# A change to a kernel

A Trainium2 kernel in raw Bass. Each change is traced through the code before it is run; then its result is given, and at the end why.

## The inputs

From the reference program:

~~~python
D_MODEL = 1024
BATCH = 1
SEQ = 512
DEPTH = 4
N_MIXERS = 3
N_FOX_LAYERS = (DEPTH + 2) // 3
N_GLA_LAYERS = (DEPTH + 1) // 3
N_GDN_LAYERS = DEPTH // 3
RMS_EPS = 1e-6
FOX_HEADS = 8
FOX_HEAD_DIM = D_MODEL // FOX_HEADS
FOX_WIDTH = FOX_HEADS * FOX_HEAD_DIM
FOX_BLOCK = 128
FOX_FGATE_BIAS = 3.0
FOX_IN_DIM = 4 * FOX_WIDTH + FOX_HEADS
GLA_HEADS = 4
GLA_KEY_DIM = D_MODEL // 2 // GLA_HEADS
GLA_VAL_DIM = D_MODEL // GLA_HEADS
GLA_WIDTH = GLA_HEADS * GLA_VAL_DIM
GLA_RANK = 16
GLA_TAU = 16.0
GLA_CHUNK = 64
GLA_IN_DIM = 2 * GLA_HEADS * GLA_KEY_DIM + 2 * GLA_WIDTH + GLA_RANK
GDN_QK_HEADS = 4
GDN_V_HEADS = 8
GDN_HEAD_DIM = D_MODEL // GDN_V_HEADS
GDN_WIDTH = GDN_V_HEADS * GDN_HEAD_DIM
GDN_CONV = 4
GDN_CHUNK = 64
GDN_CONV_DIM = 2 * GDN_QK_HEADS * GDN_HEAD_DIM + GDN_WIDTH
GDN_IN_DIM = GDN_CONV_DIM + GDN_WIDTH + 2 * GDN_V_HEADS
DEPTH_2 = 2
CHUNK = 64
Q_BLOCK = 128
N_MIXERS_2 = 2
ATTN_HEADS = 8
ATTN_HEAD_DIM = 64
ROPE_DIM = ATTN_HEAD_DIM // 4
def setup_inputs(seed=0):
    out = dict(first_inputs(seed))
    for name, value in second_inputs(seed + 1).items():
        if name != "x":
            out[name + "_2"] = value
    return out
def setup_inputs(seed=0):
    import zlib
    import numpy as np
    out = dict(_drawn_inputs(seed))
    spreads = {}
    factors = {'fox_q_gain': 8.0,
     'fox_k_gain': 8.0,
     'gla_o_gain': 3.705,
     'gdn_o_gain': 5.068,
     'attn_lambda_q1_2': 171.264,
     'attn_lambda_q2_2': 8.0,
     'attn_lambda_k2_2': 8.0,
     'attn_subln_g_2': 126.862,
     'attn_lambda_k1_2': 8.0}
    for name, (base, spread) in spreads.items():
        noise = np.random.default_rng([zlib.crc32(name.encode()), seed]).standard_normal(out[name].shape)
        drawn = base * np.exp(spread * noise) if base else spread * noise
        out[name] = jnp.asarray(drawn.astype(out[name].dtype))
    for name, factor in factors.items():
        out[name] = (out[name] * factor).astype(out[name].dtype)
    return out
~~~

## The kernel

This version passes the check below. Parts that the changes do not touch are left out, as marked.

~~~python
from contextlib import ExitStack
import concourse.bass as bass
import numpy as np
from concourse import mybir
F32 = mybir.dt.float32
F32R = mybir.dt.float32r
BF16 = mybir.dt.bfloat16
ALU = mybir.AluOpType
ACT = mybir.ActivationFunctionType
AX = mybir.AxisListType.X
P = 128
SEQ = 512
D = 1024
TT = SEQ // P
KT = D // P
COLS = 512
HALF = 4
D_FF = 2816
FT = D_FF // P
FOX_HEADS = 8
GLA_HEADS = 4
GLA_RANK = 16
GDN_QK = 4
GDN_V = 8
ATTN_HEADS = 8
CHUNK = 64
RMS_EPS = 1e-6
# ... lines 28 to 34 left out
DVE_STEPS = (1, 4, 7, 9, 11, 14, 17)
LAST_STEP = 17
# ... lines 37 to 42 stand in the diff
    steps = []
    for c in range(2, 16):
# ... lines 45 to 49 left out
def staggered():
    for n in range((TT + 1) * TURNS + TURNS // 2):
        for g in range(2):
            at = n - g * (TURNS // 2)
# ... lines 54 to 66 left out
def block_masks():
    row, col = np.arange(P)[:, None], np.arange(P)[None, :]
# ... lines 69 to 72 left out
def plan(layers):
    stages = []
    at = dict(pair=0, full=0, filled=0, act=0, dve=0, gated=0, small=0, loads=0, rms=0, roots=0,
              squares=0, norms=0, added=0, mixer={})
    def stage(kind, pairs=0, panels=0, full=0, filled=0, act=0, dve=0, gated=0,
              small=0, loads=0, rms=0, roots=0, squares=0, norms=0, added=0, **more):
        st = dict(kind=kind, panels=panels, n_full=full, n_act=act, n_dve=dve, **{k: at[k] for k in at if k != "mixer"})
        st.update(more)
        st["nth"] = at["mixer"].get(kind, 0)
        at["mixer"][kind] = st["nth"] + 1
        before = stages[-1] if stages else None
        st["free0"] = (st["act"], st["dve"])
        if before and before["kind"] in ("project", "ffn_up") and kind in ("project", "ffn_up", "join"):
            st["free0"] = (st["act"] - before["n_act"] // before["panels"], st["dve"] - before["n_dve"] // before["panels"])
        st["after_fill"] = [s["kind"] for s in stages if s["kind"] not in ("prep", "loads")][-1:] in (["fill"], ["join"])
        st["mixer"] = [s["kind"] for s in stages if s["kind"] not in ("prep", "loads")][-1:] in (
            [["fox"], ["gla"], ["gdn"], ["attn"]])
        earlier = [s["norm"] for s in stages if "norm" in s]
        st["source"] = "xn" if earlier[-1:] == ["rms"] else "x"
        stages.append(st)
        for key, n in (("pair", pairs), ("full", full), ("filled", filled), ("act", act), ("dve", dve),
                       ("gated", gated), ("small", small), ("loads", loads), ("rms", rms),
                       ("roots", roots), ("squares", squares), ("norms", norms), ("added", added)):
            at[key] += n
    def fill(norm, which=0):
        stage("fill", filled=8, dve=8, norm=norm, which=which, rms=int(norm == "rms"),
              roots=TT * (norm != "plain"), last=False)
    def join(weights, layer, keep, norm, which, last=False):
# ... lines 101 to 103 left out
        stage("join", fox=n_fox + 1 if weights.startswith("fox") else 0, pairs=len(slots) // 2, full=2 * TT - 1, filled=0 if last else 8, dve=0 if last else 8,
              weights=weights, layer=layer, keep=keep, norm=norm, which=which, rms=int(norm == "rms"),
              roots=TT * (norm != "plain"), added=2 * TT, slots=slots, last=last, up=weights.startswith("ffn"))
# ... lines 107 to 112 left out
    def project(weights, layer, col, panels, rows, by, to, gated=0, sides=()):
        stage("project", pairs=panels, panels=panels, full=3 * panels, weights=weights, layer=layer, col=col,
              rows=rows, by=by, to=to, sides=sides, nth_layer=0, act=4 * panels * (by == "act"), dve=4 * panels * (by == "dve"), gated=gated)
    n_fox = n_ffn = 0
    loads(0)
    for n, name in enumerate(layers):
        if n == 0:
            fill("plain" if name == "attn" else "rms", n)
        if name == "fox":
            stage("prep", layer_kind="fox", layer=n_fox, small=1)
            stage("fox", layer=n_fox, pairs=8, full=24, gated=KT, roots=8)
            loads(n + 1)
            mixed(n, "fox_w_out", n_fox)
            n_fox += 1
# ... lines 127 to 135 stand in the diff
            stage("prep", layer_kind="gdn", layer=0, small=1)
            project("gdn_w_in", 0, 0, 4, False, "dve", "conv", sides=(None, "gdn logits", "gdn turned", "gdn sums"))
            project("gdn_w_in", 0, 2 * D, 2, False, "act", "silu D")
            stage("gdn", gated=KT, squares=16, norms=2, roots=2)
# ... lines 140 to 161 left out
def six_mixer_stack(nc, t, out):
# ... lines 163 to 165 left out
    with ctx:
        base = -(-nc.sbuf_base // 64) * 64
        KB = 1024
        def sb(name, offset_kb, shape, dt=F32):
            return nc.alloc_sbuf_tensor_at(name, shape, dt, offset=base + int(offset_kb * KB))
        raw = sb("weights_raw", 0, [P, 2, HALF, COLS])
        w_hi = sb("weights_high", 16, [P, 2, HALF, COLS], F32R)
        w_lo = sb("weights_low", 32, [P, 2, HALF, COLS], F32R)
        x = sb("x", 48, [P, TT, D])
        xt_hi = sb("xt_high", 64, [P, KT, SEQ], F32R)
        xt_lo = sb("xt_low", 80, [P, KT, SEQ], F32R)
        buf_a = sb("A", 96, [P, 8, SEQ])
        buf_b = sb("B", 112, [P, 8, SEQ])
        buf_c = sb("C", 128, [P, 8, SEQ])
        buf_d = sb("D", 144, [P, 8, SEQ])
# ... lines 181 to 205 left out
        cols = sb("columns", C0 + 4.5, [P, 96])
# ... lines 207 to 214 left out
        squares = sb("squares", 72, [P, 2, SEQ])
# ... lines 216 to 223 left out
        low_rank = sb("gate_low_rank", 160, [P, SEQ])
        resets = sb("chunk_resets", 162, [P, SEQ])
        gate_abs = sb("gate_absolute", 164, [P, 2, SEQ])
# ... lines 227 to 235 stand in the diff
        key_rows = sb("key_rows", 64, [P, TT, GDN_QK * P])
# ... lines 237 to 244 left out
        u_rows = buf_c[:].rearrange("p (t c) (a n) -> p t (c a) n", t=TT, n=P)
# ... lines 246 to 249 left out
        selector = sb("row_selector", 192, [P, 16, P])
# ... lines 251 to 257 left out
        head_squares = sb("head_squares", 152, [P, 2, SEQ])
        head_norms = sb("head_norms", 156, [P, 4, 8])
        fox_selector = sb("fox_row_selector", 192, [P, FOX_HEADS, P], F32R)
        cum_split = sb("cumulated_high_and_low", 196, [P, SEQ], F32R)
        gated = sb("gated", 72, [P, SEQ])
        norm_r = sb("norm_reciprocals", 74, [P, SEQ])
        norm_u = sb("norm_mean_squares", 76, [P, SEQ])
        norm_t = sb("norm_newton", 78, [P, SEQ])
        gated_2 = sb("gated_second", 78, [P, SEQ])
        bank = [ctx.enter_context(nc.psum_tensor(f"bank{n}", [P, SEQ], F32)) for n in range(8)]
        def sem(name):
            return ctx.enter_context(nc.semaphore(name))
        w_loaded = [sem("even_slot_loaded"), sem("odd_slot_loaded")]
        w_high = sem("slot_high_done")
        w_split = sem("slot_split")
        w_used = [sem("even_slot_used"), sem("odd_slot_used")]
        bank_full = sem("bank_full")
        fill_full = sem("fill_bank_full")
        act_freed = sem("banks_freed_by_act")
        dve_freed = sem("banks_freed_by_dve")
# ... lines 278 to 297 left out
        squares_done = sem("squares_done")
# ... lines 299 to 302 left out
        fox = {n: sem("fox_" + n) for n in (
            "consts", "logits", "log", "cum_rows", "cum_split", "squares", "sums", "rows", "rows_turned", "q_taken", "k_taken",
            "v_taken", "z_taken", "silu", "scores", "exps", "normed", "max", "turned", "turned_used", "out_full",
            "out_taken")}
        diff = {n: sem("attn_" + n) for n in (
            "selector", "lam_in", "lam_out", "scores", "max", "exps", "mixed", "turned", "turned_used", "out_full",
            "out_taken", "spread")}
# ... lines 310 to 316 stand in the diff
        solve = {n: [sem(f"gdn_{n}_{g}") for g in range(2)] for n in (
            "build_full", "differences", "decays", "lower", "late", "full", "act", "dve", "kbg", "ws", "v_new", "update",
            "state", "out_full", "out_free")}
        def solved(eng, g, tt, n, also=("act", "dve")):
# ... lines 321 to 329 left out
        def prep_loads(st):
            kind, layer = st["layer_kind"], st["layer"]
# ... lines 332 to 355 left out
        def gated_tile(st, h):
            if st["kind"] == "project":
                return gated_conv
            if st["kind"] == "fox":
                return fox_gated[:, h % 2]
            return gated if h % 2 == 0 else gated_2
        def wait_all(eng, *needs):
            for _, v in needs:
                if not isinstance(v, int):
                    eng.compute_val(v)
# ... lines 366 to 368 left out
        def wait_bank(eng, st, j, b):
            if b < 3:
                eng.wait_ge(bank_full, st["full"] + 3 * j + b + 1)
            else:
                eng.wait_ge(w_used[1], st["pair"] + j + 1)
        block = ctx.enter_context(nc.Block())
        @block.sync
        def _(sp):
            for tt in range(TT):
                sp.dma_start(x[:, tt], t["x"][0, tt * P:tt * P + P]).then_inc(x_loaded[tt], 16)
            def load_slot(pair, odd, parts):
                if not (isinstance(pair, int) and pair == 0):
                    sp.wait_ge(w_split, 8 * pair - 4 + 4 * odd)
                for dst, src in parts:
                    sp.dma_start(raw[:, odd][dst], src).then_inc(w_loaded[odd], 16)
            for st in stages:
                if st["kind"] == "project":
# ... lines 386 to 392 left out
                    panel(st["pair"], slice(st["col"], st["col"] + COLS))
                    if st["panels"] > 2:
                        with sp.Fori(1, st["panels"]) as j:
# ... lines 396 to 404 stand in the diff
                                 w[:, HALF * odd + 2 * m:HALF * odd + 2 * m + 2, col:col + COLS]) for m in range(2)])
                if st["kind"] == "ffn_up":
                    half = COLS // 2
# ... lines 408 to 464 left out
        def _(pe):
# ... lines 466 to 470 left out
            def three(out_ap, left, right, first, last):
                lh, ll = left
                rh, rl = right
                pe.matmul(out_ap, lh, rh, start=first, stop=False)
                pe.matmul(out_ap, lh, rl, start=False, stop=False)
                return pe.matmul(out_ap, ll, rh, start=False, stop=last)
            def side(st, name, four):
                last = bank[4 * four + 3]
# ... lines 479 to 481 left out
                if name == "gdn turned":
                    pe.wait_ge(gdn["rows"], 1)
                    for tt in range(TT):
                        ins = pe.transpose(last[:, 2 * GDN_V * tt:2 * GDN_V * (tt + 1)],
# ... lines 486 to 497 stand in the diff
                    pe.matmul(columns[:, 0:32], chunk_tri[:], small[:, 0], start=True, stop=True)
# ... lines 499 to 601 left out
            def turn_rows(nth, src, tt):
                pe.wait_ge(rows_ready, TT * nth + tt + 1)
                for g in range(2):
                    for k in range(4):
                        kt = 4 * g + k
                        ins = pe.transpose(bank[2 * tt + g][:, k * P:k * P + P], src[:, tt, kt * P:kt * P + P], ident[:])
                    ins.then_inc(fill_full, 1)
            def small_logits(st, dst):
                pe.wait_ge(small_split, st["small"])
                for kt in range(KT):
                    for v in (xt_hi, xt_lo):
# ... lines 613 to 618 stand in the diff
                    ins = pe.matmul(dst[0:n_rows], pick[:, 15 - row:15 - row + n_rows], squares[:, k % 2],
                                    start=k == 0, stop=k == len(rows) - 1)
                    ins.then_inc(squares_used, 1)
            def spread(st, n, counter, freed, n_rows, dst):
                if n >= 4:
                    pe.wait_ge(gated_raw, st["gated"] + freed(n))
                pe.matmul(dst[:], selector[0:n_rows, n], norm_r[0:n_rows], start=True, stop=True).then_inc(counter, 1)
            for st in stages:
                kind, nth = st["kind"], st["nth"]
                if kind == "fill":
                    for tt in range(2):
                        turn_rows(st["filled"] // 8, xn if st["norm"] == "rms" else x, tt)
                if kind == "project":
# ... lines 632 to 634 left out
                if kind == "join":
                    slots, n_slots = st["slots"], len(st["slots"])
                    hi, lo = (h_hi, h_lo) if st["up"] else (g_hi, g_lo)
                    def slot_is_split(n):
                        k0, k = slots[n]
                        if st["up"]:
                            pe.wait_ge(h_low, FT * st["layer"] + k0 + k)
                        else:
                            pe.wait_ge(gated_low, st["gated"] - KT + k0 + k)
                    def add_slot(n, b, opens=False):
# ... lines 645 to 648 left out
                        for j, m in order:
                            if opens:
                                pe.wait_ge(w_split, 8 * (st["pair"] + n // 2) + 4 * (n % 2) + 2 * m + j + 1)
                            first, last = n == 0 and m == 0, n == n_slots - 1 and m == k - 1
# ... lines 653 to 691 left out
                if kind == "fox":
                    def rows_pair(p, half):
                        at, tiles = 8 * (st["pair"] + p), (2 * half, 2 * half + 1)
                        for odd in range(2):
                            for b in tiles:
# ... lines 697 to 702 left out
                                for k in range(HALF):
                                    if b == 0:
                                        pe.wait_ge(w_split, at + 4 * odd + k + 1)
                                    kt = HALF * odd + k
# ... lines 707 to 725 left out
                    def chunk(c, odd):
# ... lines 727 to 730 left out
                        elif not odd:
# ... lines 732 to 750 stand in the diff
                            pe.wait_ge(fox["exps"], 32 * nth + n - 2)
                        dst, keys = bank[2 + n % 3], (i + 1) * P
                        pe.matmul(dst[:, 0:keys], q_t[:, h, i * P:i * P + P], k_t[:, h, 0:keys], start=True, stop=False)
# ... lines 754 to 806 left out
                if kind == "attn":
# ... lines 808 to 828 left out
                    def weigh_values(h):
# ... lines 830 to 835 left out
                        ins.then_inc(diff["out_full"], 1)
# ... lines 837 to 846 left out
                    norm_sums(st, list(range(8)), 8, bank[2])
                    pe.wait_ge(diff["selector"], 1)
                    pe.wait_ge(rows_r, st["norms"] + 1)
# ... lines 850 to 862 stand in the diff
                        if tt >= 2:
                            pe.wait_ge(gla["inner"], tt - 1)
                        for h in range(GLA_HEADS):
                            ins = pe.matmul(bank[2 + tt % 2][:, h * P:h * P + P], buf_b[:, 4 + h, tt * P:tt * P + P],
                                            buf_b[:, h, tt * P:tt * P + P], start=True, stop=True)
                        ins.then_inc(gla["inner_full"], 1)
                    inside(0)
                    pe.wait_ge(gla["keys_rows"], TT)
                    for tt in range(TT):
                        if tt + 1 < TT:
                            inside(tt + 1)
                        pe.wait_ge(gla["inner"], tt + 1)
                        if tt:
                            pe.wait_ge(gla["out_taken"], 2 * tt)
                        for h in range(GLA_HEADS):
                            for m in range(2):
                                at = (h % 2) * 256 + m * P
# ... lines 880 to 882 left out
                        for half in range(2):
                            c = 2 * tt + half
                            rows = slice(CHUNK * half, CHUNK * half + CHUNK)
                            if c:
                                pe.wait_ge(gla["state"], c)
                            for h in range(GLA_HEADS if c else 0):
                                for m in range(2):
                                    at = (h % 2) * 256 + m * P + CHUNK * half
# ... lines 891 to 895 left out
                                if half == 1 and h % 2 == 1:
                                    ins.then_inc(gla["out_full"], 1)
                            if c < 7:
                                for h in range(GLA_HEADS):
                                    ins = pe.matmul(bank[6 + h // 2][:, (h % 2) * 256:(h % 2) * 256 + 256],
                                                    k_rows[rows, tt, h * P:h * P + P],
# ... lines 902 to 912 stand in the diff
                    norm_sums(st, list(range(8)), 8, bank[1])
                    pe.wait_ge(rows_r, st["norms"] + 1)
                    for n in range(8):
                        if n >= 2:
                            pe.wait_ge(gdn["qk_ready"], n - 1)
                        pe.matmul(bank[4 + n % 2][:], selector[0:8, n], norm_r[0:8], start=True, stop=True)\
                            .then_inc(gdn["spread"], 1)
                    pe.wait_ge(gdn["qk_ready"], 8)
                    for tt in range(TT):
                        if tt >= 2:
                            pe.wait_ge(gdn["keys_rows"], tt - 1)
# ... lines 924 to 936 left out
                    def build(tt, g):
# ... lines 938 to 940 left out
                        at = slice(tt * P, tt * P + P)
# ... lines 942 to 1027 left out
                    def write_state(c, g):
                        tt, rows = c // 2, slice(CHUNK * (c % 2), CHUNK * (c % 2) + CHUNK)
                        pe.wait_ge(solve["v_new"][g], c + 1)
                        if c < 2 * TT - 1:
# ... lines 1032 to 1034 left out
                            ins.then_inc(solve["update"][g], 1)
# ... lines 1036 to 1039 left out
                        if c % 2:
                            ins.then_inc(solve["out_full"][g], 1)
                    for tt, g, turn in staggered():
                        if tt < TT and turn == 0:
                            build(tt, g)
                        if tt < TT and turn >= BUILD_TURNS:
                            solve_step(tt, g, turn - BUILD_TURNS + 1)
                        if tt and turn in RECURRENCE_TURNS:
                            part = RECURRENCE_TURNS.index(turn)
                            (write_state if part % 2 else read_state)(2 * (tt - 1) + part // 2, g)
                    norm_sums(st, list(range(8)), 8, bank[0], base=8)
                    pe.wait_ge(rows_r, st["norms"] + 2)
                    for h in range(GDN_V):
                        spread(st, h, gdn["norm_spread"], lambda n: n - 3, 8, bank[4 + h % 4])
        @block.scalar
        def _(act):
            steps = [0]
            def link(ins):
                steps[0] += 1
                ins.then_inc(act_step, 1)
                act.wait_ge(act_step, steps[0])
            def load_norm(norm, which):
                vectors = [(norm_w, "norm_w")] if norm == "rms" else [(norm_w, norm + "_g_2"), (norm_b, norm + "_b_2")]
                for dst, name in vectors:
                    act.dma_start(dst[:], across(t[name][which])).then_inc(rows_loaded, 16)
            def load_vectors(st):
                if st["gated"]:
                    act.wait_ge(gated_low, st["gated"])
                for dst, src in prep_loads(st):
                    with nc.allow_non_contiguous_dma(reason="a few kilobytes of small vectors"):
                        act.dma_start(dst, src).then_inc(mixer_loaded, 16)
            def weights_high(pair, odd):
                if isinstance(pair, int) and pair >= n_pairs:
                    return
                used = [] if isinstance(pair, int) and pair == 0 else [(w_used[odd], pair)]
                wait_all(act, (w_loaded[odd], 32 * (pair + 1)), *used)
                act.activation(w_hi[:, odd], raw[:, odd], ACT.Copy).then_inc(w_high, 1)
            def high(st, h):
                if st["kind"] == "project":
                    act.wait_ge(dve_freed, st["dve"] + h + 1)
                else:
                    act.wait_ge(gated_raw, st["gated"] + h + 1)
                act.activation(g_hi[:, h], gated_tile(st, h)[:], ACT.Copy).then_inc(gated_high, 1)
            def root(st, n, ap):
                act.wait_ge(root_in, st["roots"] + n + 1)
                act.activation(ap, ap, ACT.Sqrt).then_inc(root_out, 1)
# ... lines 1086 to 1092 stand in the diff
                    act.activation(o, src, ACT.Square).then_inc(squares_done, 1)
            def behind(st, n):
                if st["to"] == "gate G":
                    high(st, n)
                else:
                    act.wait_ge(dve_freed, st["dve"] + n + 1)
# ... lines 1099 to 1106 stand in the diff
                    act.wait_ge(gla["sums"], h + 1)
                    act.activation(decayed[:, h], gate_log[:, h % 2], ACT.Exp, scale=1 / 16.0)\
# ... lines 1109 to 1123 left out
            for st in stages:
# ... lines 1125 to 1294 left out
                if kind == "attn":
# ... lines 1296 to 1316 left out
                    def take_out(h):
                        act.wait_ge(diff["out_full"], h + 1)
                        act.activation(buf_d[:, h], bank[7][:], ACT.Copy).then_inc(diff["out_taken"], 1)
# ... lines 1320 to 1325 left out
                            take_out(n // TT - 1)
                    take_pair(n_all - 1)
                    take_out(ATTN_HEADS - 1)
                    act.wait_ge(diff["out_taken"], ATTN_HEADS)
                    square_tiles(st, [buf_d[:, h] for h in range(ATTN_HEADS)])
                    root(st, 0, norm_t[0:8])
# ... lines 1332 to 1352 stand in the diff
                    square_tiles(st, [buf_a[:, n] for n in range(8)])
                    root(st, 0, norm_t[0:8])
                    for tt in range(TT):
                        act.wait_ge(gdn["keys_full"], tt + 1)
                        act.activation(key_rows[:, tt], bank[6 + tt % 2][:], ACT.Copy).then_inc(gdn["keys_rows"], 1)
                    def decays(tt, g):
# ... lines 1359 to 1366 left out
                    def take_step(tt, g, n):
                        four = slice(4 * g, 4 * g + 4)
                        act.wait_ge(solve["full"][g], LAST_STEP * tt + n)
                        if n == 2:
                            act.wait_ge(solve["late"][g], tt + 1)
                        dst = {1: x2, 2: x3, 3: x4, 5: x1, 6: x2, 8: x3, 10: x4, 11: x1, 12: x3, 13: x4, 15: x1,
# ... lines 1373 to 1375 left out
                    for tt, g, turn in staggered():
# ... lines 1377 to 1380 left out
                        if tt and turn == RECURRENCE_TURNS[-1]:
                            act.wait_ge(solve["out_full"][g], tt)
                            act.activation(u_rows[:, tt - 1, 4 * g:4 * g + 4],
                                           bank[6 + g][:].rearrange("p (a n) -> p a n", n=P), ACT.Copy)\
                                .then_inc(solve["out_free"][g], 1)
                    for g in range(2):
                        act.wait_ge(solve["out_free"][g], TT)
                    square_tiles(st, [u_rows[:, :, h] for h in range(GDN_V)], base=8)
                    root(st, 1, norm_t[0:8])
                    for h in range(GDN_V):
                        high(st, h)
        @block.vector
        def _(dve):
            steps = [0]
            def link(ins):
                steps[0] += 1
                ins.then_inc(dve_step, 1)
                dve.wait_ge(dve_step, steps[0])
            def low(st, h):
                dve.wait_ge(gated_high, st["gated"] + h + 1)
                dve.tensor_tensor(g_lo[:, h], gated_tile(st, h)[:], g_hi[:, h].bitcast(F32), ALU.subtract).then_inc(gated_low, 1)
            def newton(u, y, t):
# ... lines 1403 to 1405 left out
            def rsqrt(st, n, u, root_of, y, t):
                dve.tensor_copy(root_of, u).then_inc(root_in, 1)
                dve.wait_ge(root_out, st["roots"] + n + 1)
                link(dve.reciprocal(y, root_of))
                return newton(u, y, t)
            def norm_rows(st, src, n_rows, count, eps, norm=0, base=0, n_squares=16):
                dve.wait_ge(squares_used, st["squares"] + base + n_squares)
                u, y, t = norm_u[0:n_rows], norm_r[0:n_rows], norm_t[0:n_rows]
                link(dve.tensor_scalar(u, src[0:n_rows], 1.0 / count, eps, ALU.mult, ALU.add))
                rsqrt(st, norm, u, t, y, t).then_inc(rows_r, 1)
            def make_selector(counter, n=16):
                dve.tensor_copy(selector[:, 0:n], ident[:, 0:n].unsqueeze(2).to_broadcast([P, n, P]))\
                    .then_inc(counter, 1)
            def taps(y, u, weights):
                last = len(weights) - 1
# ... lines 1421 to 1424 left out
            def prep(st):
# ... lines 1426 to 1440 left out
                if st["layer_kind"] == "fox":
# ... lines 1442 to 1444 left out
                    dve.tensor_tensor(fox_selector[:], *pick_row, ALU.add).then_inc(fox["consts"], 1)
            def by_tile(ap):
                return ap.rearrange("p (t n) -> p t n", t=TT)
            def side(st, name, four):
                last = bank[4 * four + 3]
# ... lines 1450 to 1457 left out
                    link(dve.memset(resets[:].rearrange("p (c l) -> p c l", l=CHUNK)[:, :, 0:1], 0.0))
# ... lines 1459 to 1471 stand in the diff
                    dve.wait_ge(gla["log"], h + 1)
                    link(dve.tensor_tensor(a_, x_, a_, ALU.subtract))
                    dve.tensor_tensor_scan(x_, resets[:], a_, 0.0, ALU.mult, ALU.add).then_inc(gla["sums"], 1)
# ... lines 1475 to 1497 left out
            for st in stages:
# ... lines 1499 to 1799 left out
                if kind == "gla":
# ... lines 1801 to 1816 left out
                    for c in range(7):
# ... lines 1818 to 1822 left out
                        for g in range(2):
                            dve.wait_ge(gla["update"], 2 * c + g + 1)
                            for h in (2 * g, 2 * g + 1):
# ... lines 1826 to 1829 left out
                                else:
                                    ins = dve.scalar_tensor_tensor(
                                        new[:, o], old[:, o], decayed[:, h, CHUNK * (c + 1) - 1:CHUNK * (c + 1)], src,
                                        ALU.mult, ALU.add)
                                if h < 3:
                                    link(ins)
# ... lines 1836 to 1845 stand in the diff
                        link(dve.scalar_tensor_tensor(o, buf_a[:, n], cols[:, 4 + n % 2:5 + n % 2],
                                                      bank[4 + h][:], ALU.mult, ALU.mult))
                        dve.tensor_tensor(o, o, buf_d[:, n], ALU.mult).then_inc(gated_raw, 1)
# ... lines 1849 to 1851 left out
                if kind == "gdn":
# ... lines 1853 to 1856 left out
                    dve.wait_ge(w_used[1], st["pair"])
# ... lines 1858 to 1997 left out
~~~

## The check

Each version is built for the chip and then run in the instruction-level simulator with its race detector on. The run must end, and the outputs must be finite and agree with the reference within bounds. A version can fail by a data race, a semaphore race, a deadlock, NaN or inf, wrong values, a read of memory that it has not written, or a refusal by the build. The simulator fills memory that was never written with NaN and refuses most reads of bytes that still belong to an earlier tile.

## Change 1, to the kernel above

~~~diff
--- before.py
+++ after.py
@@ -37,6 +37,7 @@
 BUILD_TURNS = 5
 TURNS = BUILD_TURNS + LAST_STEP
 RECURRENCE_TURNS = (1, 3, 6, 9)
+GLA_FILLERS = {0: (2, 0), 1: (2, 1), 2: (3, 0), 3: (3, 1), 5: (4, 0), 6: (4, 1)}
 FOX_COLS = (0, COLS, D, D + COLS, 2 * D, 3 * D, 2 * D + COLS, 3 * D + COLS)
 FOX_ROWS = (True, True, True, True, True, False, True, False)
 def fox_fillers():
@@ -127,9 +128,8 @@
         if name == "gla":
             stage("prep", layer_kind="gla", layer=0, small=1)
             project("gla_w_in", 0, D, 2, True, "dve", "C", sides=(None, "gla logits"))
-            project("gla_w_in", 0, 0, 2, False, "dve", "A", sides=("gla gate 0", "gla gate 1"))
-            project("gla_w_in", 0, 2 * D, 2, False, "act", "silu D", sides=("gla gate 2", "gla gate 3"))
-            stage("gla", gated=KT, squares=8, norms=1, roots=1)
+            project("gla_w_in", 0, 0, 2, False, "dve", "A", sides=("gla gates 0", "gla gates 2"))
+            stage("gla", layer=0, pairs=2, full=6, gated=KT, squares=8, norms=1, roots=1)
             loads(n + 1)
             mixed(n, "gla_w_out", 0)
         if name == "gdn":
@@ -227,9 +227,9 @@
         gate_log = sb("gate_logarithm", 168, [P, 2, SEQ])
         grown = sb("inverse_decay", 184, [P, GLA_HEADS, SEQ])
         decayed = sb("decay", 176, [P, GLA_HEADS, SEQ])
-        gla_state = sb("gla_state", 88, [P, 2, GLA_HEADS * 256])
-        k_rows = sb("keys_decayed_rows", 64, [P, TT, GLA_HEADS * P])
-        inner = sb("scores_in_chunks", 72, [P, 2, GLA_HEADS, P])
+        gla_state = sb("gla_state", 184, [P, 2, GLA_HEADS * 256])
+        k_rows = sb("keys_decayed_rows", 160, [P, TT, GLA_HEADS * P])
+        inner = sb("scores_in_chunks", 168, [P, 2, GLA_HEADS, P])
         up_rows = sb("gate_up_weights", C0 + 5.375, [P, SEQ])
         def heads(name, offset_kb):
             return sb(name, offset_kb, [P, GDN_V, P])
@@ -310,7 +310,7 @@
         fox_rsqrt = sem("fox_head_norms_done")
         gla = {n: sem("gla_" + n) for n in (
             "low_rows", "gates", "abs", "log", "sums", "decays", "keys", "keys_turned", "keys_rows",
-            "inner_full", "inner", "out_full", "out_taken", "update", "state", "spread")}
+            "inner_full", "inner", "out_full", "out_taken", "update", "state", "z_taken", "spread")}
         gdn = {n: sem("gdn_" + n) for n in (
             "silu", "rows", "turned", "logits", "logs", "g", "sums", "columns", "exps", "factors", "spread", "qk_ready", "keys_full",
             "keys_rows", "values_full", "values_rows", "selector", "norm_spread")}
@@ -396,9 +396,9 @@
                             panel(st["pair"] + j, bass.ds(st["col"] + COLS * j, COLS))
                     else:
                         panel(st["pair"] + 1, slice(st["col"] + COLS, st["col"] + 2 * COLS))
-                if st["kind"] == "fox":
-                    w = t["fox_w_in"][st["layer"]].rearrange("(kt p) n -> p kt n", p=P)
-                    for p, col in enumerate(FOX_COLS):
+                if st["kind"] in ("fox", "gla"):
+                    w = t[st["kind"] + "_w_in"][st["layer"]].rearrange("(kt p) n -> p kt n", p=P)
+                    for p, col in enumerate(FOX_COLS if st["kind"] == "fox" else (2 * D, 2 * D + COLS)):
                         for odd in range(2):
                             load_slot(st["pair"] + p, odd, [
                                 ((slice(None), slice(2 * m, 2 * m + 2)),
@@ -486,12 +486,13 @@
                                            small_rows[0:2 * GDN_V, tt * P:tt * P + P], ident[0:2 * GDN_V, 0:2 * GDN_V])
                     ins.then_inc(gdn["turned"], 1)
                     return {3: (gdn["logits"], 1)}
-                if name.startswith("gla gate"):
+                if name.startswith("gla gates"):
                     h = int(name[-1])
                     pe.wait_ge(gla["low_rows"], 1)
-                    pe.matmul(last[:], up_rows[0:GLA_RANK, h * P:h * P + P], low_rank[0:GLA_RANK],
-                              start=True, stop=True).then_inc(gla["gates"], 1)
-                    return {3: (gla["abs"], h + 1)}
+                    for m in range(2):
+                        pe.matmul(bank[4 * four + 2 + m][:], up_rows[0:GLA_RANK, (h + m) * P:(h + m) * P + P],
+                                  low_rank[0:GLA_RANK], start=True, stop=True).then_inc(gla["gates"], 1)
+                    return {2: (gla["abs"], h + 1), 3: (gla["abs"], h + 2)}
                 if name == "gdn sums":
                     columns = bank[4 * four + 2]
                     pe.wait_ge(gdn["g"], 1)
@@ -613,6 +614,20 @@
                         ins = pe.matmul(dst[:], s_pair[:, kt], v[:, kt], start=kt == 0 and v is xt_hi,
                                         stop=kt == KT - 1 and v is xt_lo)
                 ins.then_inc(small_full, 1)
+            def piece(pair, b, odd, dst, rows):
+                for k in range(HALF):
+                    if b == 0:
+                        pe.wait_ge(w_split, 8 * pair + 4 * odd + k + 1)
+                    kt = HALF * odd + k
+                    if rows:
+                        sides = [v[:, kt, b * P:b * P + P] for v in (xt_hi, xt_lo)], [v[:, odd, k] for v in (w_hi, w_lo)]
+                    else:
+                        sides = [v[:, odd, k, b * P:b * P + P] for v in (w_hi, w_lo)], [v[:, kt] for v in (xt_hi, xt_lo)]
+                    ins = three(dst[:], *sides, kt == 0, kt == KT - 1)
+                if b == 3:
+                    ins.then_inc(w_used[odd], 1)
+                elif odd:
+                    ins.then_inc(bank_full, 1)
             def norm_sums(st, rows, n_rows, dst, base=0, norm=0):
                 for k, row in enumerate(rows):
                     pe.wait_ge(squares_done, st["squares"] + base + k + 1)
@@ -732,19 +747,7 @@
                             m = c - 2
                             taken = fox["z_taken"] if m // 4 % 2 else fox["v_taken"]
                             pe.wait_ge(taken, 8 * nth + 4 * (m // 8) + m % 4 + 1)
-                        for k in range(HALF):
-                            if b == 0:
-                                pe.wait_ge(w_split, 8 * pair + 4 * odd + k + 1)
-                            kt = HALF * odd + k
-                            if FOX_ROWS[p]:
-                                sides = [v[:, kt, b * P:b * P + P] for v in (xt_hi, xt_lo)], [v[:, odd, k] for v in (w_hi, w_lo)]
-                            else:
-                                sides = [v[:, odd, k, b * P:b * P + P] for v in (w_hi, w_lo)], [v[:, kt] for v in (xt_hi, xt_lo)]
-                            ins = three(bank[c % 2][:], *sides, kt == 0, kt == KT - 1)
-                        if b == 3:
-                            ins.then_inc(w_used[odd], 1)
-                        elif odd:
-                            ins.then_inc(bank_full, 1)
+                        piece(pair, b, odd, bank[c % 2], FOX_ROWS[p])
                     def scores(n):
                         h, i = divmod(n, TT)
                         if n >= 3:
@@ -850,13 +853,21 @@
                     for h in range(ATTN_HEADS):
                         spread(st, h, diff["spread"], lambda n: n - 3, 8, bank[4 + h % 4])
                 if kind == "gla":
+                    def gate_piece(c, odd):
+                        if not odd and c >= 2:
+                            pe.wait_ge(gla["z_taken"], c - 1)
+                        piece(st["pair"] + c // 4, c % 4, odd, bank[c % 2], False)
+                    pe.wait_ge(dve_freed, st["dve"] - 4)
+                    for c in range(2):
+                        for odd in range(2):
+                            gate_piece(c, odd)
                     all_free(st)
                     pe.wait_ge(gla["keys"], GLA_HEADS)
                     for tt in range(TT):
                         if tt >= 2:
                             pe.wait_ge(gla["keys_rows"], tt - 1)
                         for h in range(GLA_HEADS):
-                            ins = pe.transpose(bank[tt % 2][:, h * P:h * P + P], buf_a[:, 4 + h, tt * P:tt * P + P],
+                            ins = pe.transpose(bank[4 + tt % 2][:, h * P:h * P + P], buf_a[:, 4 + h, tt * P:tt * P + P],
                                                ident[:])
                         ins.then_inc(gla["keys_turned"], 1)
                     def inside(tt):
@@ -902,11 +913,19 @@
                                                     c_rows[rows, tt, h * 256:h * 256 + 256], start=True, stop=True)
                                     if h % 2:
                                         ins.then_inc(gla["update"], 1)
-                    norm_sums(st, [n // 2 for n in range(8)], GLA_HEADS, bank[0])
+                            if c in GLA_FILLERS:
+                                gate_piece(*GLA_FILLERS[c])
+                    for odd in range(2):
+                        gate_piece(5, odd)
+                    norm_sums(st, [n // 2 for n in range(8)], GLA_HEADS, bank[2])
+                    for odd in range(2):
+                        gate_piece(6, odd)
                     pe.wait_ge(gla["state"], 8)
                     pe.wait_ge(rows_r, st["norms"] + 1)
                     for h in range(GLA_HEADS):
                         spread(st, h, gla["spread"], None, GLA_HEADS, bank[4 + h])
+                    for odd in range(2):
+                        gate_piece(7, odd)
                 if kind == "gdn":
                     all_free(st)
                     pe.wait_ge(gdn["silu"], 16)
@@ -1086,7 +1105,7 @@
             def square_tiles(st, tiles, base=0):
                 for k, src in enumerate(tiles):
                     n = st["squares"] + base + k
-                    if k >= 2:
+                    if k >= 2 or st["kind"] == "gla" and base:
                         act.wait_ge(squares_used, n - 1)
                     o = squares[:, k % 2] if len(src.shape) == 2 else \
                         squares[:, k % 2].rearrange("p (t n) -> p t n", t=TT)
@@ -1099,8 +1118,7 @@
                     dst = buf_a[:, n] if n < 8 else buf_b[:, n - 8]
                     act.activation(dst, dst, ACT.Silu).then_inc(gdn["silu"], 1)
             def side(st, name):
-                if name.startswith("gla gate"):
-                    h = int(name[-1])
+                for h in (int(name[-1]), int(name[-1]) + 1) if name.startswith("gla gates") else ():
                     act.wait_ge(gla["abs"], h + 1)
                     link(act.activation(gate_abs[:, h % 2], gate_abs[:, h % 2], ACT.Exp, scale=-1.0))
                     act.activation(gate_abs[:, h % 2], gate_abs[:, h % 2], ACT.Ln, bias=1.0).then_inc(gla["log"], 1)
@@ -1332,21 +1350,40 @@
                     for h in range(ATTN_HEADS):
                         high(st, h)
                 if kind == "gla":
+                    def take_gate(n):
+                        wait_bank(act, st, n // 4, n % 4)
+                        act.activation(buf_d[:, n], bank[n % 2][:], ACT.Silu).then_inc(gla["z_taken"], 1)
+                    take_gate(0)
+                    take_gate(1)
                     for tt in range(TT):
                         act.wait_ge(gla["keys_turned"], tt + 1)
                         if tt == 0:
                             act.wait_ge(gla["keys"], GLA_HEADS)
-                        act.activation(k_rows[:, tt], bank[tt % 2][:], ACT.Copy).then_inc(gla["keys_rows"], 1)
+                        act.activation(k_rows[:, tt], bank[4 + tt % 2][:], ACT.Copy).then_inc(gla["keys_rows"], 1)
                     for tt in range(TT):
                         for g in range(2):
                             act.wait_ge(gla["out_full"], 2 * tt + g + 1)
                             act.activation(buf_a[:, 4 * g:4 * g + 4, tt * P:tt * P + P],
                                            bank[4 + g][:].rearrange("p (n l) -> p n l", l=P), ACT.Copy)\
                                 .then_inc(gla["out_taken"], 1)
+                        if tt == 1:
+                            take_gate(2)
+                            weights_high(st["pair"] + 1, 0)
+                        if tt == 2:
+                            take_gate(3)
+                            weights_high(st["pair"] + 1, 1)
                     act.wait_ge(gla["out_taken"], 2 * TT)
-                    square_tiles(st, [buf_a[:, n] for n in range(8)])
+                    square_tiles(st, [buf_a[:, n] for n in range(2)])
+                    take_gate(4)
+                    take_gate(5)
+                    square_tiles(st, [buf_a[:, n] for n in range(2, 8)], base=2)
+                    take_gate(6)
                     root(st, 0, norm_t[0:GLA_HEADS])
-                    for n in range(8):
+                    high(st, 0)
+                    weights_high(st["pair"] + 2, 0)
+                    take_gate(7)
+                    weights_high(st["pair"] + 2, 1)
+                    for n in range(1, 8):
                         high(st, n)
                 if kind == "gdn":
                     act.wait_ge(w_used[1], st["pair"])
@@ -1459,13 +1496,12 @@
                 if name == "gdn logits":
                     dve.tensor_tensor(small_rows[0:2 * GDN_V], last[0:2 * GDN_V], small_sum[0:2 * GDN_V], ALU.add)\
                         .then_inc(gdn["rows"], 1)
-                if name.startswith("gla gate"):
-                    h = int(name[-1])
+                for h in (int(name[-1]), int(name[-1]) + 1) if name.startswith("gla gates") else ():
                     x_, a_ = gate_log[:, h % 2], gate_abs[:, h % 2]
                     dve.wait_ge(gla["gates"], h + 1)
                     if h >= 2:
                         dve.wait_ge(gla["decays"], 2 * h - 2)
-                    link(dve.tensor_scalar(x_, last[:], cols[:, h:h + 1], None, ALU.add))
+                    link(dve.tensor_scalar(x_, bank[4 * four + 2 + h % 2][:], cols[:, h:h + 1], None, ALU.add))
                     dve.scalar_tensor_tensor(a_, x_, -1.0, x_, ALU.mult, ALU.max).then_inc(gla["abs"], 1)
                     dve.wait_ge(gla["abs"], h + 1)
                     link(dve.tensor_scalar(x_, x_, 0.0, None, ALU.min))
@@ -1836,10 +1872,11 @@
                         ins.then_inc(gla["state"], 1)
                         dve.wait_ge(gla["state"], c + 1)
                     make_selector(gla["state"])
-                    norm_rows(st, bank[0], GLA_HEADS, 2 * P, RMS_EPS, n_squares=8)
+                    norm_rows(st, bank[2], GLA_HEADS, 2 * P, RMS_EPS, n_squares=8)
                     for n in range(8):
                         h = n // 2
                         dve.wait_ge(gla["spread"], h + 1)
+                        dve.wait_ge(gla["z_taken"], n + 1)
                         if n >= 2:
                             dve.wait_ge(gated_low, st["gated"] + n - 1)
                         o = gated_tile(st, n)[:]
~~~

### Trace

1. The diff in order, facts only.
 - `GLA_FILLERS` maps c = 0, 1, 2, 3, 5, 6 to half pieces of gate columns 2, 3, 4.
 - The plan drops the silu D projection, gives the gla stage `pairs=2, full=6`, and pairs the gate sides.
 - `gla_state` moves from 88 to 184 KiB, `k_rows` from 64 to 160, `inner` from 72 to 168.
 - Semaphore `z_taken` is added; the sync queue loads two gla weight pairs.
 - PE: `gla gates` writes banks 4*four+2 and +3. `piece` is factored out. gla issues `gate_piece` into banks 0 and 1, key transposes go to banks 4 and 5, and norm sums go to bank 2.
 - ACT: `take_gate`, `weights_high` and a split `square_tiles`.
 - DVE: looped gate sides, bank 2 for norms, a wait on `z_taken`.

2. Plan and counts. Each gla pair has eight half pieces. For b = 0, 1, 2 the odd half increments `bank_full`, three per pair and six in all, matching `full=6`. For b = 3 the increment goes to `w_used[odd]`. `take_gate(4)` waits `bank_full` at full+3*1+0+1 = full+4, which is pieces 0, 1, 2 and then 4. `take_gate(3)` waits `w_used[1]` >= pair+1, raised by piece (3,1). `take_gate(7)` waits pair+2. The counts agree.

3. The moved buffers. `k_rows` is 4*512*4 = 8 KiB, 160 to 168, over `low_rank`, `resets` and `gate_abs`. `inner` is 2*4*128*4 = 4 KiB, 168 to 172, over `gate_log`. `gla_state` is 2*1024*4 = 8 KiB, 184 to 192, exactly over `grown`. Are the old bytes still wanted? ACT fills `k_rows` after `gla["keys"]` reaches 4, which requires the gates to have been turned into decays and applied. The retained `decayed` at 176 to 184 is untouched. The exact last reader of `grown` is in left-out DVE lines; the printed order puts the keys before any state update.

4. Gate sides. For four = 0, h = 0 and 1 land in banks 2 and 3; for four = 1, h = 2 and 3 land in banks 6 and 7. DVE reads `bank[4 * four + 2 + h % 2]`, the same banks. The returned waits `{2: abs h+1, 3: abs h+2}` protect both before the projection reuses them. DVE issues `abs` for h, then waits `log` h+1, which ACT supplies in the same h order. There is no cycle.

5. First pieces. `pe.wait_ge(gla dve_freed, st["dve"] - 4)` in effect waits until the first A panel's four banks have been taken, so banks 0 and 1 are free while banks 4 to 7 drain. Piece 2 waits `z_taken` 1 for bank 0, piece 3 waits 2 for bank 1, piece 7 waits 6. Each is the previous occupant's evacuation.

6. Banks in the main loop. Gates use 0 and 1, scores 2 and 3, outputs 4 and 5, updates 6 and 7. Key transposes in 4 and 5 follow `all_free`, and PE waits `keys_rows` 4 before writing outputs there. Norm sums in bank 2 come after DVE's `inner` 4 has been awaited; the last reader of bank 2 is tt = 2. No bank conflict follows.

7. Could the fillers deadlock? At c = 2 and 3 PE issues (3,0) and (3,1), raising both `w_used`. ACT at tt = 1 has seen `out_full` 4, takes gate 2 and converts slot 0 of pair+1. PE at c = 4 needs `out_taken` 4, given before that. At c = 5 piece (4,0) waits `z_taken` 3 and the split slot. At tt = 2 ACT converts slot 1 after `out_full` 6, which c = 5's output raises, ahead of (4,1) at c = 6. The increments of `w_split` are in left-out lines, so its supplier cannot be checked.

8. Tail. `square_tiles(..., base=2)` waits `squares_used` >= squares+1 for its first tile, because of the added `st["kind"] == "gla" and base`. That covers the reuse of the two square slots. `high(st, 0)` needs `gated_raw` 1, which needs `spread` 1 and `z_taken` 1, both earlier than piece 7. The ordering finishes.

9. The three moved buffers left 64 to 96 KiB, where `xt_hi` (64 to 80) and `xt_lo` (80 to 96) live, because gate pieces still read them. What else is written there during gla? `squares = sb("squares", 72, [P, 2, SEQ])` is unchanged: slot 0 occupies 72 to 74, slot 1 74 to 76. `xt_hi` kt occupies 64+2*kt, so those are `xt_hi[:, 4]` and `xt_hi[:, 5]`. `norm_r` at 74, `norm_u` at 76, `norm_t` and `gated_2` at 78, and `gated` at 72 likewise cover kt = 4 to 7.

10. When are they written against the last gate reads? The fillers finish only piece 4. After c = 7 PE runs `gate_piece(5, odd)`; with odd = 1, k = 0 and 1 it reads `xt_hi[:, 4]` and `xt_hi[:, 5]`. ACT meanwhile takes the last outputs on `out_full` 8, which c = 7 raises before piece 5 is issued. It waits its own `out_taken` 8, then runs `square_tiles` on two tiles. Since k is 0 and 1 with base 0, there is no `squares_used` wait. It writes 72 to 76 KiB straight away, ahead of `take_gate(5)`.

11. Does anything make ACT wait for piece 5? The only such wait is `take_gate(5)`, placed after those two squares. Does anything make PE finish piece 5 before ACT starts? `out_full` 8 belongs to an earlier matmul. The Trainium skill's overview page says engines run in parallel and are ordered only by semaphores, so the ACT write and the PE read are unordered. This pair exists on every schedule.

12. The later pieces are hit too. Piece 6 follows `norm_sums`, which awaited all eight `squares_done`, so kt 4 and 5 certainly hold squares and gates 6 and 7 would be wrong. DVE's `norm_rows` writes `norm_u` in kt 6 after `squares_used` 8, raised before piece 6 reads kt 6, which is a second unordered pair. Piece 7 reads after `rows_r`, so its row data is also replaced.

13. Weighing. On a chip wrong gates in columns 5 to 7 could reach the outputs, but in the check the unordered ACT write to `squares` against the PE read of `xt_hi[:, 4:6]` comes first, in piece 5. The forecast is a data race found by the detector in the gla stage, with wrong values as the consequence behind it. The unseen `w_split` supplier is the smaller doubt.

Verdict before the run: it fails with a data race (chance of passing: 4 in 100).

### Result

The version failed with a data race.

~~~text
RaceCondition: Single-core race (core 0)
WRITE(squares_90) without proper synchronization with prior op READ(xt_high_53) which is PE instruction #1997, but this WRITE is only synchronized with PE instructions through #1984.
Prior Instruction I-3052 :  PE Matmult out=[dt.float32@bank1_set:[[512, 128], [1, 512]]] in=[dt.float32r@xt_high_53_set+2048:[[4096, 128], [1, 512]], dt.float32r@weights_high_50_set+2176:[[4096, 128], [1, 128]]] start_tensor_calc=False stop_tensor_calc=False tile_size=(128, 128) tile_position=(0, 0) 
Current Instruction I-12602 : ACT Activation wait:S[gla_out_taken]>=8 out=[dt.float32@squares_90_set:[[1024, 128], [1, 512]]] in=[dt.float32@A_55_set:[[4096, 128], [1, 512]], 0, 1, 0] func=ActivationFunctionType.Square  update:S[squares_done]++1
  F
~~~

## Trying a fix

Steps 9 to 12 found this fault. Offset 2048 in `xt_high` is kt 4; weight offset 2176 is odd slot, b = 1, so piece 5. PE #1985 to #1996 are its twelve even-slot matmuls, and #1997 opens the odd half. All late gates must precede `squares` and `norm_*`.

~~~diff
--- before.py
+++ after.py
@@ -916,15 +916,12 @@
                             if c in GLA_FILLERS:
                                 gate_piece(*GLA_FILLERS[c])
-                    for odd in range(2):
-                        gate_piece(5, odd)
+                    for c in range(5, 8):
+                        for odd in range(2):
+                            gate_piece(c, odd)
                     norm_sums(st, [n // 2 for n in range(8)], GLA_HEADS, bank[2])
-                    for odd in range(2):
-                        gate_piece(6, odd)
                     pe.wait_ge(gla["state"], 8)
                     pe.wait_ge(rows_r, st["norms"] + 1)
                     for h in range(GLA_HEADS):
                         spread(st, h, gla["spread"], None, GLA_HEADS, bank[4 + h])
-                    for odd in range(2):
-                        gate_piece(7, odd)
                 if kind == "gdn":
                     all_free(st)
@@ -1374,13 +1371,10 @@
                             weights_high(st["pair"] + 1, 1)
                     act.wait_ge(gla["out_taken"], 2 * TT)
-                    square_tiles(st, [buf_a[:, n] for n in range(2)])
-                    take_gate(4)
-                    take_gate(5)
-                    square_tiles(st, [buf_a[:, n] for n in range(2, 8)], base=2)
-                    take_gate(6)
+                    for n in range(4, 8):
+                        take_gate(n)
+                    square_tiles(st, [buf_a[:, n] for n in range(8)])
                     root(st, 0, norm_t[0:GLA_HEADS])
                     high(st, 0)
                     weights_high(st["pair"] + 2, 0)
-                    take_gate(7)
                     weights_high(st["pair"] + 2, 1)
                     for n in range(1, 8):
~~~

`take_gate(7)` waits for `w_used[1]` at pair + 2, raised by the last matmul that reads `xt_hi`, so every square, norm row and `gated` write follows all gate reads. Pieces 6 and 7 wait only for `z_taken` 5 and 6, which ACT supplies without needing a square, so no cycle appears. Counts and space are unchanged. The risk is a second fault in left-out lines, such as the supplier of `w_split` or the placement of `g_hi`. Chance of passing: 83 in 100.

The patched version passed the check.

The pass confirms that the unordered overwrite is cured on the check's run; no chip run was made. The waits are needed while scratch overlays `xt_hi`. "All late gates must precede" is too strong: scratch moved to free bytes would also do. Piece 6 no longer fills the norm wait, and the `base` clause in `square_tiles` is now dead.

## Why change 1 failed

The deciding rule is the code's layout plus the Trainium skill's overview page: engines are ordered only by semaphores. In the kernel before the change, the gate projection was an earlier stage and nothing in the gla stage projected from `xt_hi` afterwards, so the same overlay was safe. A chip would be harmed: piece 6 follows all eight `squares_done`, so it reads overwritten activations even without the race (not run).

The trace in hindsight. The forecast was right. Steps 9 to 11 decided it. Step 11 is false in "The only such wait is `take_gate(5)`": `take_gate(6)` and the `squares_used` wait of the base = 2 squares also imply that piece 5 is done; all come after the first two writes, so the finding stands. Step 5 misquotes "gla dve_freed"; the code has `pe.wait_ge(dve_freed, st["dve"] - 4)`. Step 12's second unordered pair, `norm_u` over kt 6, is ordered in the patched version, where `squares_used` 8 follows piece 7. Step 3 on `grown` and step 7 on `w_split` rested on left-out lines; the patch edits neither part, and the patched version passed.

To carry over. When a projection is moved into a later stage, list every scratch buffer of that stage that overlays the projection's inputs, including those that the change does not move. For each, either move it to free bytes or find a semaphore that puts its writes after the last projection read of those bytes.
